# A change to a kernel

A Trainium2 kernel in Tile. Each change is traced through the code before it is run; then its result is given, and at the end why.

## The inputs

From the reference program:

~~~python
D_MODEL = 2048
BATCH = 1
SEQ = 256
DEPTH = 1
N_MEM = 256
HEAD_DIM = 128
N_ATTN_HEADS = 8
ATTN_WIDTH = N_ATTN_HEADS * HEAD_DIM
CONV_CH = D_MODEL // 2
MIX_WIDTH = ATTN_WIDTH + CONV_CH
IN_WIDTH = 3 * ATTN_WIDTH + 2 * CONV_CH
CONV_K = 31
MOBA_BLOCK = 256
MOBA_TOPK = 3
Q_CHUNK = 64
N_BUCKETS = 32
MAX_DISTANCE = 2048
N_CROSS_HEADS = 4
CROSS_HEAD_DIM = 128
CROSS_WIDTH = N_CROSS_HEADS * CROSS_HEAD_DIM
D_FF = 4 * D_MODEL
EPS = 1e-6
kernel_name = "hybrid_moba_conformer_xattn_block"
_drawn_inputs = setup_inputs
def setup_inputs(seed: int = 0) -> dict:
    key = jax.random.key(seed)
    ks = jax.random.split(key, 24)
    f32 = jnp.float32
    nrm = lambda k, shape, s: jax.random.normal(k, shape, f32) * s
    gain = lambda k, shape: 1.0 + 0.02 * jax.random.normal(k, shape, f32)
    L = DEPTH
    return {
        "x": jax.random.normal(ks[0], (BATCH, SEQ, D_MODEL), f32),
        "mem": jax.random.normal(ks[1], (BATCH, N_MEM, D_MODEL), f32),
        "g_mix": gain(ks[2], (L, D_MODEL)),
        "w_in": nrm(ks[3], (L, D_MODEL, IN_WIDTH), D_MODEL ** -0.5),
        "conv_w": nrm(ks[4], (L, CONV_K, CONV_CH), CONV_K ** -0.5),
        "conv_b": nrm(ks[5], (L, CONV_CH), 0.02),
        "conv_ln_g": gain(ks[6], (L, CONV_CH)),
        "conv_ln_b": nrm(ks[7], (L, CONV_CH), 0.02),
        "w_out": nrm(ks[8], (L, MIX_WIDTH, D_MODEL), MIX_WIDTH ** -0.5),
        "rel_bias": nrm(ks[9], (N_BUCKETS, N_ATTN_HEADS), 0.5),
        "g_cross": gain(ks[10], (L, D_MODEL)),
        "g_mem": gain(ks[11], (L, D_MODEL)),
        "wq_c": nrm(ks[12], (L, D_MODEL, CROSS_WIDTH), D_MODEL ** -0.5),
        "wk_c": nrm(ks[13], (L, D_MODEL, CROSS_WIDTH), D_MODEL ** -0.5),
        "wv_c": nrm(ks[14], (L, D_MODEL, CROSS_WIDTH), D_MODEL ** -0.5),
        "wo_c": nrm(ks[15], (L, CROSS_WIDTH, D_MODEL), CROSS_WIDTH ** -0.5),
        "g_mlp": gain(ks[16], (L, D_MODEL)),
        "w1": nrm(ks[17], (L, D_MODEL, D_FF), D_MODEL ** -0.5),
        "w2": nrm(ks[18], (L, D_FF, D_MODEL), D_FF ** -0.5),
        "g_final": gain(ks[19], (D_MODEL,)),
    }
def setup_inputs(seed=0):
    import zlib
    import numpy as np
    out = dict(_drawn_inputs(seed))
    spreads = {}
    factors = {'g_mix': 5.311,
     'conv_b': 3.026,
     'conv_ln_g': 5.439,
     'conv_ln_b': 6.724,
     'g_cross': 8.0,
     'g_mem': 8.0,
     'g_mlp': 10.147,
     'g_final': 8.443}
    for name, (base, spread) in spreads.items():
        noise = np.random.default_rng([zlib.crc32(name.encode()), seed]).standard_normal(out[name].shape)
        drawn = base * np.exp(spread * noise) if base else spread * noise
        out[name] = __import__('jax').numpy.asarray(drawn.astype(out[name].dtype))
    for name, factor in factors.items():
        out[name] = (out[name] * factor).astype(out[name].dtype)
    return out
~~~

## The kernel

This version passes the check below.

~~~python
import math
from contextlib import ExitStack
import concourse.bass as bass
import concourse.tile as tile
from concourse import mybir
from concourse.masks import make_identity
from concourse._compat import with_exitstack
F32 = mybir.dt.float32
F32R = mybir.dt.float32r
AF = mybir.ActivationFunctionType
OP = mybir.AluOpType
AX = mybir.AxisListType
P = 128
T = 256
D = 2048
KT = D // P
CONV_CH = 1024
CONV_K = 31
N_HEADS = 8
N_CROSS = 4
N_BUCKETS = 32
MAX_DISTANCE = 2048
EPS = 1e-6
SCALE = 128 ** -0.5
MASK = -1.0e30
U0, V0, QK0, MK0, MV0, WOUT0, WQ0, WO0, MLP0, NSTEP = 0, 16, 24, 40, 44, 48, 64, 68, 72, 200
G_MIX, G_CROSS, G_MEM, G_MLP, CB, LG, LB, CW = 0, 16, 32, 48, 64, 72, 80, 88
NPAR = CW + 8 * CONV_K
RAW_BUFS = 4
SPLIT_BUFS = 3
AHEAD = 2
WOUT_ORDER = [(0, 0), (1, 0), (2, 0), (0, 1), (1, 1), (2, 1), (3, 0), (3, 1)]
STEP_US = 5.25
PARTED = {2: (3, 7, 11), 6: (24, 28, 32), 24: (3, 7, 11), 50: (3, 7, 11), 77: (24, 28, 32),
          104: (3, 7, 11), 136: (3, 7, 11), 168: (3, 7, 11)}
WARM = 14
ROOM = 128
ACT_SHIFT = (0, 0, 96, 96)
S_SHIFT = {"a0": 32, "a1": 32, "c0": 96, "c1": 96}
MIX_STEP = 16
def bucket(d):
    half = N_BUCKETS // 2
    if d < half:
        return d
    b = half + int(math.log(d / half) / math.log(MAX_DISTANCE / half) * (N_BUCKETS - half))
    return min(b, N_BUCKETS - 1)
class Metered:
    def __init__(self, eng):
        self.eng, self.at = eng, 0.0
    def __getattr__(self, name):
        op = getattr(self.eng, name)
        def issue(out, *args, **kw):
            self.at += 0.12 + 1.05e-3 * out.free_size()
            return op(out, *args, **kw)
        return issue
class Bank:
    def __init__(self, ap):
        self.ap = ap
        self.begun = False
@with_exitstack
def tile_hybrid_block(ctx: ExitStack, tc: tile.TileContext, xT, memT, w, par, rel, gfin, out):
    nc = tc.nc
    act, dve, pool, pe = nc.scalar, Metered(nc.vector), nc.gpsimd, nc.tensor
    ctx.enter_context(tc.manual_schedule())
    sb = ctx.enter_context(tc.tile_pool(name="sb", bufs=1))
    ps = ctx.enter_context(tc.tile_pool(name="ps", bufs=1, space=bass.MemoryType.PSUM))
    dr = ctx.enter_context(tc.tile_pool(name="dr", bufs=1, space=bass.MemoryType.DRAM))
    count = [0]
    def nm(s):
        count[0] += 1
        return f"{s}_{count[0]}"
    def ring(shape=(P, 512)):
        return sb.tile(list(shape), F32, tag="ring", name=nm("ring"), bufs=7)
    def small():
        return sb.tile([P, 16], F32, tag="small", name=nm("small"), bufs=4)
    def bank(tag):
        return Bank(ps.tile([P, 512], F32, tag=tag, name=nm(tag), bufs={"mm": 4, "cv": 2, "sm": 2}[tag]))
    def mm(bk, o, lhsT, rhs, stop):
        pe.matmul(o, lhsT=lhsT, rhs=rhs, start=not bk.begun, stop=stop, skip_group_check=True)
        bk.begun = True
    def mm3(bk, o, a, b, stop):
        mm(bk, o, a[0], b[0], False)
        mm(bk, o, a[0], b[1], False)
        mm(bk, o, a[1], b[0], stop)
    ident = sb.tile([P, P], F32, name="ident")
    ones = sb.tile([P, P], F32, name="ones")
    part = sb.tile([P, NPAR], F32, name="part")
    rr = sb.tile([P, 16], F32, name="rr")
    def col(base, i):
        return part[:, base + i:base + i + 1]
    hT = [sb.tile([P, 4, T], F32, tag=f"hT{g}", name=f"hT{g}") for g in range(4)]
    raw, wh, wl = {}, {}, {}
    def load(j):
        if j < NSTEP:
            raw[j] = sb.tile([P, 2048], F32, tag="raw", name=f"raw{j}", bufs=RAW_BUFS)
            if j:
                nc.sync.dma_start(raw[j], w[j])
    nc.sync.dma_start(part[:, 0:CB], par[:, 0:CB])
    load(0)
    for i in range(4):
        act.dma_start(hT[0][:, i, :], xT[:, i, :])
        nc.sync.dma_start(raw[0][:, i * 512:(i + 1) * 512], w[0, :, i * 512:(i + 1) * 512])
    for g in range(1, 4):
        nc.sync.dma_start(hT[g], xT[:, 4 * g:4 * g + 4, :])
        load(g)
    nc.sync.dma_start(part[:, CB:], par[:, CB:])
    relt = sb.tile([8, N_BUCKETS], F32, name="relt")
    nc.sync.dma_start(relt, rel)
    pool.memset(ones, 1.0)
    make_identity(nc, ident)
    act.activation(rr[:, 14:15], ones[:, 0:1], AF.Copy)
    warm = bank("sm")
    for i in range(WARM):
        pe.transpose(warm.ap[:, (i % 4) * P:(i % 4 + 1) * P], ones, ident)
    hooks = {}
    def at(place, j, fn, frac=0):
        hooks.setdefault((place, j), []).append((frac, fn))
    def run_hooks(place, j):
        for _, fn in hooks.pop((place, j), []):
            fn()
    def split_tiles(j):
        first = MIX_STEP if V0 <= j < QK0 or MV0 <= j < WOUT0 else 0
        for x, d in (("wh", wh), ("wl", wl)):
            d[j] = sb.tile([P, 2048 + ROOM], F32R, tag=x, name=f"{x}{j}", bufs=SPLIT_BUFS)[:, first:first + 2048]
    def split_high(j):
        if j < NSTEP:
            split_tiles(j)
            act.activation(wh[j], raw[j], AF.Copy)
    def on_pool(j):
        return 8 <= j < WOUT0 and j % 7 == 4
    def split_low(j):
        if j < NSTEP:
            if on_pool(j):
                for i in range(4):
                    s = slice(i * 512, (i + 1) * 512)
                    pool.tensor_sub(wl[j][:, s], raw[j][:, s], wh[j].bitcast(F32)[:, s])
            else:
                dve.tensor_sub(wl[j], raw[j], wh[j].bitcast(F32))
    act_tiles = {}
    def shifted(tag, shift, name=None):
        t = sb.tile([P, 8 * T + ROOM], F32R, tag=tag, name=nm(name or tag))
        return tuple(t[:, shift + i * 4 * T:shift + (i + 1) * 4 * T].rearrange("p (a b) -> p a b", a=4)
                     for i in range(2))
    def new_act(g):
        act_tiles[g] = shifted(f"act{g}", (ACT_SHIFT[g] + MIX_STEP) % ROOM)
    def split_act(g, src, gain, i):
        hi, lo = act_tiles[g]
        c = col(gain, 4 * g + i)
        act.activation(hi[:, i, :], src[:, i, :], AF.Copy, scale=c)
        dve.scalar_tensor_tensor(lo[:, i, :], src[:, i, :], c, hi.bitcast(F32)[:, i, :],
                                 op0=OP.mult, op1=OP.subtract)
    def split_act_group(g, src, gain):
        new_act(g)
        for i in range(4):
            split_act(g, src, gain, i)
    def act_pair(kt):
        hi, lo = act_tiles[kt // 4]
        return hi[:, kt % 4, :], lo[:, kt % 4, :]
    class Stats:
        def __init__(self, n, eps):
            self.n, self.eps, self.acc = n, eps, None
        def add(self, src, eng):
            if self.acc is None:
                self.acc = sb.tile([P, 2, T], F32, tag="acc512", name=nm("acc512"))
                act.activation(self.acc, src, AF.Square)
            else:
                sq = ring((P, 2, T))
                act.activation(sq, src, AF.Square)
                eng.tensor_tensor(self.acc, self.acc, sq, op=OP.add)
        def group(self, src, eng):
            self.add(src[:, 0:2, :], eng)
            self.add(src[:, 2:4, :], eng)
        def fold(self):
            dve.tensor_tensor(self.acc[:, 0, :], self.acc[:, 0, :], self.acc[:, 1, :], op=OP.add)
        def totals(self):
            bk = bank("sm")
            for t in range(2):
                mm(bk, bk.ap[:, t:t + 1], self.acc[:, 0, t * P:(t + 1) * P], ones[:, 0:1], True)
            self.tot = bk.ap
        def chain(self, r):
            rsqrt(self.tot[:, 0:2], r, 2, self.n, self.eps)
    def rsqrt(tot, r, k, n, eps):
        s = small()
        v, y, a = s[:, 0:k], s[:, k:2 * k], s[:, 2 * k:3 * k]
        dve.tensor_scalar(v, tot, 1.0 / n, eps, op0=OP.mult, op1=OP.add)
        act.activation(y, v, AF.Sqrt)
        dve.reciprocal(y, y)
        dve.tensor_tensor(a, v, y, op=OP.mult)
        dve.tensor_tensor(a, a, y, op=OP.mult)
        dve.tensor_scalar(a, a, -0.5, 1.5, op0=OP.mult, op1=OP.add)
        dve.tensor_tensor(r, y, a, op=OP.mult)
    def spread(r):
        bk = bank("sm")
        for t in range(2):
            pe.transpose(bk.ap[:, t * P:(t + 1) * P], r[:, t:t + 1].to_broadcast([P, P]), ident)
        rb = sb.tile([P, T], F32, tag="Rb", name=nm("Rb"), bufs=2)
        act.copy(rb, bk.ap[:, :T])
        return rb
    def twice(rb):
        return rb.unsqueeze(1).to_broadcast([P, 2, T])
    def pair(ap):
        return ap.rearrange("p (a b) -> p a b", a=2)
    r_x, r_m, r_ln, r_1, r_2, rs_1 = (rr[:, 2 * i:2 * i + 2] for i in range(6))
    dram_rev = dr.tile([8, P * 383], F32, name="dram_rev")
    bias = sb.tile([P, 8, T], F32, tag="acc0", name="bias")
    def make_bias():
        rev = sb.tile([P, 2, T + CONV_K - 1], F32, tag="hp", name="rev", bufs=4)
        rev = rev.rearrange("p a b -> p (a b)")[0:8, 0:512]
        pool.memset(rev[:, 0:384], MASK)
        d = 0
        while d < T:
            e = d
            while e + 1 < T and bucket(e + 1) == bucket(d):
                e += 1
            b = bucket(d)
            pool.tensor_copy(rev[:, 255 - e:256 - d], relt[:, b:b + 1].to_broadcast([8, e - d + 1]))
            d = e + 1
        return rev
    def spread_bias():
        act.dma_start(dram_rev.rearrange("h (p j) -> h p j", p=P),
                      rev[:, 0:383].unsqueeze(1).to_broadcast([8, P, 383]))
    def load_bias():
        nc.sync.dma_start(bias, bass.AP(tensor=dram_rev.tensor, offset=dram_rev.offset + 127,
                                        ap=[[382, P], [P * 383, 8], [1, T]]))
    pe_units = {}
    def weight_stationary(j, banks, kg, acts, kts=4, cols=512, last=None):
        units = []
        nf = cols // P
        for i in range(kts):
            def unit(i=i):
                for m in range(nf):
                    s = slice(i * cols + m * P, i * cols + (m + 1) * P)
                    bk = banks[m // 2]
                    o = bk.ap[:, (m % 2) * T:(m % 2 + 1) * T]
                    hi, lo = acts(kg * 4 + i)
                    h, l = wh[j][:, s], wl[j][:, s]
                    for n, (a, b) in enumerate(((h, hi), (h, lo), (l, hi))):
                        stop = last and i == kts - 1 and n == 2
                        if 3 * (nf * i + m) + n in PARTED.get(j, ()):
                            mm(bk, o[:, 0:64], a, b[:, 0:64], False)
                            mm(bk, o[:, 64:], a, b[:, 64:], stop)
                        else:
                            mm(bk, o, a, b, stop)
            units.append(unit)
        return units
    def act_stationary(j, banks, kg, acts, last, ts=(0, 1), kts=4):
        units = []
        for i in range(kts):
            def unit(i=i):
                hi, lo = acts(kg * 4 + i)
                for t in ts:
                    s = slice(t * P, (t + 1) * P)
                    c = slice(i * 512, (i + 1) * 512)
                    mm3(banks[t], banks[t].ap, (hi[:, s], lo[:, s]), (wh[j][:, c], wl[j][:, c]),
                        last and i == kts - 1)
            units.append(unit)
        return units
    def block(j0, n, kind, acts, evac, place="pre", lag=0, tag="mm"):
        banks = []
        def open_banks():
            banks.extend([bank(tag), bank(tag)])
        for k in range(n):
            def make(k=k):
                if k == 0:
                    open_banks()
                return kind(j0 + k, banks, k, acts, last=(k == n - 1))
            pe_units[j0 + k] = make
        at(place, j0 + n + lag, lambda: evac(banks))
    st_x = Stats(D, EPS)
    RB = {}
    def split_both(j, g):
        new_act(g)
        split_tiles(j)
        for i in range(4):
            s = slice(i * 512, (i + 1) * 512)
            split_act(g, hT[g], G_MIX, i)
            act.activation(wh[j][:, s], raw[j][:, s], AF.Copy)
            dve.tensor_sub(wl[j][:, s], raw[j][:, s], wh[j].bitcast(F32)[:, s])
    split_both(0, 0)
    split_both(1, 1)
    for g in range(4):
        at("late", 2 + g // 2, lambda g=g: st_x.group(hT[g], dve))
    at("late", 4, st_x.fold)
    at("mid", 5, st_x.totals, 3)
    at("mid", 5, lambda: st_x.chain(r_x), 3)
    def spread_x():
        RB["x"] = spread(r_x)
        RB["qk"] = sb.tile([P, 2, T], F32, name="RbS")
        act.activation(RB["qk"][:, 0, :], RB["x"], AF.Copy, scale=SCALE)
        act.copy(RB["qk"][:, 1, :], RB["x"])
    at("mid", 6, spread_x, 1)
    background = []
    hp = {}
    csum = [None]
    def conv_ops(i):
        cv = [None]
        def begin():
            cv[0] = [bank("cv").ap[:, 0:T], bank("cv").ap[:, 0:T]]
        def tap(c, j):
            if c == 0 and j == 0:
                begin()
            src = hp[i][:, c, j:j + T]
            wc = col(CW, (2 * i + c) * CONV_K + j)
            if j == 0:
                dve.tensor_scalar(cv[0][c], src, wc, None, op0=OP.mult)
            else:
                dve.scalar_tensor_tensor(cv[0][c], src, wc, cv[0][c], op0=OP.mult, op1=OP.add)
        def evac():
            for c in range(2):
                act.activation(hp[i][:, c, CONV_K - 1:], cv[0][c], AF.Identity, bias=col(CB, 2 * i + c))
            done = hp[i][:, :, CONV_K - 1:]
            if i == 1:
                csum[0] = sb.tile([P, 2, T], F32, tag="acc512", name="csum")
                pool.tensor_add(csum[0], hp[0][:, :, CONV_K - 1:], done)
            elif i > 1:
                pool.tensor_add(csum[0], csum[0], done)
            return True
        for j in range(CONV_K):
            for c in range(2):
                background.append(lambda c=c, j=j: tap(c, j))
        background.append(evac)
    def evac_u(i, banks):
        hp[i] = sb.tile([P, 2, T + CONV_K - 1], F32, tag="hp", name=f"hp{i}", bufs=4)
        pool.memset(hp[i][:, :, 0:CONV_K - 1], 0.0)
        for c in range(2):
            t = ring((P, 2, T))
            dve.tensor_tensor(t, pair(banks[c].ap), twice(RB["x"]), op=OP.mult)
            act.activation(t[:, 1, :], t[:, 1, :], AF.Sigmoid)
            pool.tensor_mul(hp[i][:, c, CONV_K - 1:], t[:, 0, :], t[:, 1, :])
        conv_ops(i)
    for i in range(4):
        block(U0 + 4 * i, 4, weight_stationary, act_pair, lambda b, i=i: evac_u(i, b), lag=3 if i == 0 else 0)
    memraw = []
    st_m = Stats(D, EPS)
    MIX = ["a0", "a1", "c0", "c1"]
    def load_mem():
        for g in range(4):
            if g % 2 == 0:
                both = sb.tile([P, 8 * T + ROOM], F32, tag=f"mix{MIX[2 + g // 2]}", name=f"mem{g}")
            t = both[:, (g % 2) * 4 * T:(g % 2 + 1) * 4 * T].rearrange("p (a b) -> p a b", a=4)
            nc.sync.dma_start(t, memT[:, 4 * g:4 * g + 4, :])
            memraw.append(t)
    rev = make_bias()
    at("early", 8, spread_bias)
    at("early", 20, load_bias)
    at("early", 5, load_mem)
    for g in range(4):
        at("pre", 8 + g, lambda g=g: st_m.group(memraw[g], pool))
    at("late", 13, st_m.fold)
    at("mid", 15, st_m.totals, 2)
    at("mid", 15, lambda: st_m.chain(r_m), 2)
    def spread_m():
        RB["m"] = spread(r_m)
    at("mid", 16, spread_m, 2)
    for g in range(4):
        at("pre", (38, 39, 40, 42)[g], lambda g=g: split_act_group(g, memraw[g], G_MEM))
    vv = [None]
    def evac_v(b, banks):
        if b == 0:
            vv[0] = sb.tile([P, 2, 1024], F32, tag="acc1", name="vv")
        for t in range(2):
            act.activation(vv[0][:, t, b * 512:(b + 1) * 512], banks[t].ap, AF.Copy, scale=r_x[:, t:t + 1])
    for b in range(2):
        block(V0 + 4 * b, 4, act_stationary, act_pair, lambda bk, b=b: evac_v(b, bk))
    mix = {}
    def mix_tiles(key):
        if key not in mix:
            mix[key] = shifted(f"mix{key}", (S_SHIFT[key] + MIX_STEP) % ROOM)
        return mix[key]
    def evac_split(dst, i, src):
        hi, lo = dst
        act.activation(hi[:, i, :], src, AF.Copy)
        dve.tensor_sub(lo[:, i, :], src, hi.bitcast(F32)[:, i, :])
    def self_attention(b):
        st = {}
        s0 = QK0 + 4 * b + 4
        heads = (2 * b, 2 * b + 1)
        def evac_qk(banks):
            for h, bk in zip(heads, banks):
                st["qk", h] = ring((P, 2, T))
                dve.tensor_tensor(st["qk", h], pair(bk.ap), RB["qk"], op=OP.mult)
        def scores():
            for h in heads:
                bk = bank("sm")
                q, k = st["qk", h][:, 0, :], st["qk", h][:, 1, :]
                mm(bk, bk.ap[:, 0:P], q[:, 0:P], k[:, 0:P], True)
                mm(bk, bk.ap[:, P:3 * P], q[:, P:T], k, True)
                st["s", h] = bk.ap
        def softmax_a():
            for h in heads:
                pr, s = ring(), small()
                st["p", h], st["z", h] = pr, s
                for t, (lo, hi), bs in ((0, (0, P), bias[:, h, P:T]), (1, (P, 3 * P), bias[:, h, :])):
                    dve.tensor_tensor_reduce(pr[:, lo:hi], in0=st["s", h][:, lo:hi], in1=bs, scale=1.0,
                                             scalar=MASK, op0=OP.add, op1=OP.max, accum_out=s[:, t:t + 1])
                dve.tensor_scalar(s[:, 2:4], s[:, 0:2], -1.0, None, op0=OP.mult)
        def softmax_b():
            for h in heads:
                pr, s = st["p", h], st["z", h]
                for t, (lo, hi) in ((0, (0, P)), (1, (P, 3 * P))):
                    act.activation(pr[:, lo:hi], pr[:, lo:hi], AF.Exp, bias=s[:, 2 + t:3 + t],
                                   accum_out=s[:, 4 + t:5 + t])
        def softmax_c():
            for h in heads:
                pr, s = st["p", h], st["z", h]
                dve.reciprocal(s[:, 6:8], s[:, 4:6])
                for t, (lo, hi) in ((0, (0, P)), (1, (P, 3 * P))):
                    act.activation(pr[:, lo:hi], pr[:, lo:hi], AF.Copy, scale=s[:, 6 + t:7 + t])
        def transposes():
            for h in heads:
                bk = bank("sm")
                for i in range(3):
                    pe.transpose(bk.ap[:, i * P:(i + 1) * P], st["p", h][:, i * P:(i + 1) * P], ident)
                st["t", h] = ring()
                act.copy(st["t", h][:, 0:3 * P], bk.ap[:, 0:3 * P])
        def values():
            for h in heads:
                bk = bank("sm")
                c = slice(h * P, (h + 1) * P)
                mm(bk, bk.ap[:, 0:T], vv[0][:, 0, c], st["t", h][:, 0:T], False)
                mm(bk, bk.ap[:, P:T], vv[0][:, 1, c], st["t", h][:, T:3 * P], True)
                st["o", h] = bk.ap[:, 0:T]
        def evac_o():
            for h in heads:
                evac_split(mix_tiles(MIX[h // 4]), h % 4, st["o", h])
        block(QK0 + 4 * b, 4, weight_stationary, act_pair, evac_qk, place="early")
        at("post", s0, scores)
        at("pre", s0 + 1, softmax_a)
        at("late", s0 + 1, softmax_b)
        at("late", s0 + 1, softmax_c)
        at("mid", s0 + 4, transposes, 2)
        at("post", s0 + 4, values)
        at("pre", s0 + 5, evac_o)
    for b in range(4):
        self_attention(b)
    kv = [None, None, None]
    def evac_mk(banks):
        kvt = sb.tile([P, 2048], F32, tag="acc1", name="kvt")
        kv[0] = kvt[:, 0:1024].rearrange("p (a b) -> p a b", a=4)
        kv[1] = kvt[:, 1024:2048].rearrange("p (a b) -> p a b", a=2)
        for n in range(2):
            dve.tensor_tensor(kv[0][:, 2 * n:2 * n + 2, :], pair(banks[n].ap), twice(RB["m"]), op=OP.mult)
    def evac_mv(banks):
        for t in range(2):
            act.activation(kv[1][:, t, :], banks[t].ap, AF.Copy, scale=r_m[:, t:t + 1])
    block(MK0, 4, weight_stationary, act_pair, evac_mk)
    block(MV0, 4, act_stationary, act_pair, evac_mv)
    ln = {}
    st_c = Stats(CONV_CH, EPS)
    def body(i):
        return hp[i][:, :, CONV_K - 1:]
    def ln_mean():
        while background:
            background.pop(0)()
        bk = bank("sm")
        for i in range(2):
            mm(bk, bk.ap[:, 0:T], ones, csum[0][:, i, :], i == 1)
        ln["mean"] = bk.ap[:, 0:T]
    def ln_center():
        m = sb.tile([P, T], F32, tag="Rb", name="mean", bufs=2)
        act.activation(m, ln["mean"], AF.Copy, scale=-1.0 / CONV_CH)
        for i in range(4):
            dve.tensor_tensor(body(i), body(i), twice(m), op=OP.add)
        ln["sq"] = [sb.tile([P, 2, T], F32, tag="acc512", name="lnacc")] + [ring((P, 2, T)) for _ in range(3)]
        for i in range(4):
            act.activation(ln["sq"][i], body(i), AF.Square)
    def ln_sum():
        st_c.acc = ln["sq"][0]
        for i in range(1, 4):
            dve.tensor_tensor(st_c.acc, st_c.acc, ln["sq"][i], op=OP.add)
        st_c.fold()
    def ln_scale(i):
        y = body(i)
        dve.tensor_tensor(y, y, twice(RB["ln"]), op=OP.mult)
        sg, z = ring((P, 2, T)), ring((P, 2, T))
        for c in range(2):
            ct = 2 * i + c
            act.activation(sg[:, c, :], y[:, c, :], AF.Sigmoid, scale=col(LG, ct), bias=col(LB, ct))
            act.activation(z[:, c, :], y[:, c, :], AF.Identity, scale=col(LG, ct), bias=col(LB, ct))
        ln[i] = sg, z
    def ln_silu(i):
        sg, z = ln[i]
        dve.tensor_tensor(z, z, sg, op=OP.mult)
        hi, lo = mix_tiles(MIX[2 + i // 2])
        s = slice(2 * (i % 2), 2 * (i % 2) + 2)
        act.activation(hi[:, s, :], z, AF.Copy)
        dve.tensor_sub(lo[:, s, :], z, hi.bitcast(F32)[:, s, :])
    LN0 = 46
    at("mid", LN0, ln_mean, 2)
    at("post", LN0, ln_center)
    at("late", LN0 + 1, ln_sum)
    at("mid", LN0 + 2, st_c.totals, 3)
    at("mid", LN0 + 2, lambda: st_c.chain(r_ln), 3)
    def spread_ln():
        RB["ln"] = spread(r_ln)
    at("mid", LN0 + 3, spread_ln, 2)
    for i in range(4):
        at("pre", LN0 + 4 + i, lambda i=i: ln_scale(i))
        at("late", LN0 + 4 + i, lambda i=i: ln_silu(i))
    st_1 = Stats(D, EPS)
    def mix_pair(half):
        def acts(kt):
            t = mix[MIX[2 * half + kt // 4]]
            return t[0][:, kt % 4, :], t[1][:, kt % 4, :]
        return acts
    def add_residual(g, banks):
        for n in range(2):
            d = hT[g][:, 2 * n:2 * n + 2, :]
            dve.tensor_tensor(d, pair(banks[n].ap), d, op=OP.add)
    wout_banks = {}
    j = WOUT0
    for b, half in WOUT_ORDER:
        for kg in range(2):
            def make(j=j, b=b, half=half, kg=kg):
                if half == 0 and kg == 0:
                    wout_banks[b] = [bank("cv" if b == 2 else "mm"), bank("cv" if b == 2 else "mm")]
                return weight_stationary(j, wout_banks[b], kg, mix_pair(half), last=half == 1 and kg == 1)
            pe_units[j] = make
            j += 1
        if half == 1:
            def evac(b=b):
                add_residual(b, wout_banks[b])
                split_act_group(b, hT[b], G_CROSS)
                st_1.group(hT[b], dve if b == 3 else pool)
                if b == 3:
                    st_1.fold()
            at("early" if b == 3 else "pre", j, evac)
    at("post", WQ0, st_1.totals)
    def chain_1():
        st_1.chain(r_1)
        dve.tensor_scalar(rs_1, r_1, SCALE, None, op0=OP.mult)
    at("early", WQ0 + 1, chain_1)
    cx = {}
    cx_o = []
    def wq_units(h):
        def make():
            bk = cx["bank", h] = bank("cv")
            o = bk.ap[:, 0:T]
            j = WQ0 + h
            def unit(g):
                def go():
                    for i in range(4):
                        kt = 4 * g + i
                        s = slice(kt * P, (kt + 1) * P)
                        mm3(bk, o, (wh[j][:, s], wl[j][:, s]), act_pair(kt), kt == KT - 1)
                return go
            return [unit(g) for g in range(4)]
        return make
    def cx_q(h):
        cx["q", h] = ring()
        dve.tensor_copy(cx["q", h][:, 0:T], cx["bank", h].ap[:, 0:T])
    def cx_s(h):
        bk = bank("sm")
        for t in range(2):
            mm(bk, bk.ap[:, t * T:(t + 1) * T], cx["q", h][:, t * P:(t + 1) * P], kv[0][:, h, :], True)
        s, pr = small(), ring((P, 2, T))
        cx["p", h], cx["z", h] = pr, s
        sc = pair(bk.ap)
        dve.tensor_reduce(s[:, 0:2], sc, axis=AX.X, op=OP.max)
        dve.scalar_tensor_tensor(s[:, 2:4], s[:, 0:2], -1.0, rs_1, op0=OP.mult, op1=OP.mult)
        for t in range(2):
            act.activation(pr[:, t, :], sc[:, t, :], AF.Exp, bias=s[:, 2 + t:3 + t], scale=rs_1[:, t:t + 1],
                           accum_out=s[:, 4 + t:5 + t])
        dve.reciprocal(s[:, 6:8], s[:, 4:6])
        for t in range(2):
            dve.tensor_scalar(pr[:, t, :], pr[:, t, :], s[:, 6 + t:7 + t], None, op0=OP.mult)
    def cx_t(h):
        bk = bank("sm")
        for m in range(2):
            for t in range(2):
                pe.transpose(bk.ap[:, m * T + t * P:m * T + (t + 1) * P], cx["p", h][:, t, m * P:(m + 1) * P], ident)
        cx["t", h] = ring((P, 2, T))
        act.copy(cx["t", h], pair(bk.ap))
    def cx_v(h):
        bk = bank("sm")
        for m in range(2):
            mm(bk, bk.ap[:, 0:T], kv[1][:, m, h * P:(h + 1) * P], cx["t", h][:, m, :], m == 1)
        cx["o", h] = bk.ap[:, 0:T]
    def cx_e(h):
        if not cx_o:
            mix.clear()
            cx_o.append(mix_tiles("a0"))
        evac_split(cx_o[0], h, cx["o", h])
    for h in range(N_CROSS):
        pe_units[WQ0 + h] = wq_units(h)
        at("early", WQ0 + h + 1, lambda h=h: cx_q(h))
        if h < 3:
            at("mid", WQ0 + h + 1, lambda h=h: cx_s(h), 3 if h == 0 else 2)
        if h < 2:
            at("mid", WQ0 + h + 2, lambda h=h: cx_t(h), 2)
            at("post", WQ0 + h + 2, lambda h=h: cx_v(h))
            at("early", WQ0 + h + 3, lambda h=h: cx_e(h))
    wo_banks = {}
    st_2 = Stats(D, EPS)
    def wo_split0():
        both = [sb.tile([P, 8 * T + ROOM], F32R, tag=f"mix{k}", name=nm("wo0")) for k in ("a1", "c0")]
        mix_hi = [t[:, S_SHIFT[k]:S_SHIFT[k] + 1024] for t, k in zip(both, ("a1", "c0"))]
        mix_lo = [t[:, S_SHIFT[k] + 1024:S_SHIFT[k] + 2048] for t, k in zip(both, ("a1", "c0"))]
        cx["wo0"] = (mix_hi, mix_lo)
        for i in range(2):
            s = slice(i * 1024, (i + 1) * 1024)
            act.activation(mix_hi[i], raw[WO0][:, s], AF.Copy)
        for i in range(2):
            s = slice(i * 1024, (i + 1) * 1024)
            dve.tensor_sub(mix_lo[i], raw[WO0][:, s], mix_hi[i].bitcast(F32))
    def wo_unit(b, k):
        def go():
            if b not in wo_banks:
                wo_banks[b] = [bank("cv" if b == 2 else "mm"), bank("cv" if b == 2 else "mm")]
            banks = wo_banks[b]
            rhs = (cx_o[0][0][:, k, :], cx_o[0][1][:, k, :])
            for m in range(4):
                if b == 0:
                    s = slice((k % 2) * 512 + m * P, (k % 2) * 512 + (m + 1) * P)
                    lhs = (cx["wo0"][0][k // 2][:, s], cx["wo0"][1][k // 2][:, s])
                else:
                    s = slice(k * 512 + m * P, k * 512 + (m + 1) * P)
                    lhs = (wh[WO0 + b][:, s], wl[WO0 + b][:, s])
                bk = banks[m // 2]
                mm3(bk, bk.ap[:, (m % 2) * T:(m % 2 + 1) * T], lhs, rhs, k == 3)
        return go
    U = wo_unit
    wo_plan = {
        68: [lambda: cx_t(2), U(0, 0), lambda: cx_s(3), U(0, 1), lambda: cx_v(2), U(1, 0), lambda: cx_e(2)],
        69: [U(1, 1), lambda: cx_t(3), U(0, 2), lambda: cx_v(3), U(1, 2), lambda: cx_e(3)],
        70: [U(0, 3), U(1, 3), U(2, 0), U(2, 1)],
        71: [U(2, 2), U(2, 3), U(3, 0), U(3, 1), U(3, 2), U(3, 3)],
    }
    for jj, plan in wo_plan.items():
        pe_units[jj] = lambda plan=plan: plan
    def wo_split(b):
        split_act_group(b, hT[b], G_MLP)
    def wo_add(b):
        add_residual(b, wo_banks[b])
    def wo_turn():
        wo_add(0)
        split(71)
        wo_add(1)
        wo_split(0)
        split(72)
    at("post", 70, wo_turn)
    at("early", 72, lambda: wo_split(1))
    at("early", 73, lambda: wo_add(2))
    at("early", 73, lambda: wo_split(2))
    at("early", 74, lambda: wo_add(3))
    at("early", 74, lambda: wo_split(3))
    at("late", 72, lambda: st_2.group(hT[0], pool))
    at("late", 73, lambda: st_2.group(hT[1], pool))
    at("late", 73, lambda: st_2.group(hT[2], pool))
    at("late", 74, lambda: st_2.group(hT[3], dve))
    at("late", 75, st_2.fold)
    at("mid", 76, st_2.totals, 2)
    at("mid", 76, lambda: st_2.chain(r_2), 2)
    def spread_2():
        RB["2"] = spread(r_2)
    at("mid", 77, spread_2, 1)
    sT = {}
    acc = []
    ssq = sb.tile([P, 32], F32, name="ssq")
    gb = []
    def evac_w1(b, banks):
        sT[b] = shifted(f"mix{MIX[b]}", S_SHIFT[MIX[b]], f"s{b}")
        for n in range(2):
            y, s = ring((P, 2, T)), ring((P, 2, T))
            d = slice(2 * n, 2 * n + 2)
            dve.scalar_tensor_tensor(y, pair(banks[n].ap), 0.0, twice(RB["2"]), op0=OP.max, op1=OP.mult)
            act.activation(s, y, AF.Square)
            act.activation(sT[b][0][:, d, :], y, AF.Square)
            dve.tensor_sub(sT[b][1][:, d, :], s, sT[b][0].bitcast(F32)[:, d, :])
    def s_pair(kt):
        hi, lo = sT[kt // 4]
        return hi[:, kt % 4, :], lo[:, kt % 4, :]
    def transpose_h(t, g):
        if not acc:
            acc.extend(sb.tile([P, D], F32, tag=f"acc{i}", name=f"acc{i}") for i in range(2))
        bk = bank("sm")
        for i in range(4):
            pe.transpose(bk.ap[:, i * P:(i + 1) * P], hT[g][:, i, t * P:(t + 1) * P], ident)
        act.copy(acc[t][:, g * 512:(g + 1) * 512], bk.ap)
    for t in range(2):
        for g in range(4):
            at("mid", MLP0 + 17 + 4 * g + t, lambda t=t, g=g: transpose_h(t, g), 2)
    def load_gfin():
        for c in range(4):
            gt = sb.tile([P, 512], F32, tag=f"hT{c}", name=f"gb{c}")
            nc.sync.dma_start(gt, gfin[c * 512:(c + 1) * 512].partition_broadcast(P))
            gb.append(gt)
    at("early", MLP0 + 40, load_gfin)
    def acc_add(t, cb, bk):
        d = acc[t][:, cb * 512:(cb + 1) * 512]
        dve.tensor_tensor(d, bk.ap, d, op=OP.add)
    def acc_square(t, cb):
        d = acc[t][:, cb * 512:(cb + 1) * 512]
        act.activation(ring(), d, AF.Square, accum_out=ssq[:, 8 * t + cb:8 * t + cb + 1])
    def prepare_gain():
        for g in gb:
            pool.tensor_scalar(g, g, -0.5, None, op0=OP.mult)
    at("late", MLP0 + 44, prepare_gain)
    def finish(t, bk):
        st = small()
        part_, v, y, a = (st[:, i:i + 1] for i in range(4))
        r = rr[:, 12 + t:13 + t]
        rows = slice(t * P, (t + 1) * P)
        dve.tensor_reduce(v, ssq[:, 8 * t:8 * t + 3], axis=AX.X, op=OP.add)
        dve.tensor_scalar(part_, v, 1.0 / D, EPS, op0=OP.mult, op1=OP.add)
        ends = [acc[t][:, 1536 + i * T:1536 + (i + 1) * T] for i in range(2)]
        for i, d in enumerate(ends):
            dve.tensor_tensor(d, bk.ap[:, i * T:(i + 1) * T], d, op=OP.add)
        for i, d in enumerate(ends):
            act.activation(ring()[:, 0:T], d, AF.Square, accum_out=ssq[:, 8 * t + 3 + i:8 * t + 4 + i])
            pool.tensor_mul(d, d, gb[3][:, i * T:(i + 1) * T])
        for i in range(2):
            dve.scalar_tensor_tensor(part_ if i == 0 else v, ssq[:, 8 * t + 3 + i:8 * t + 4 + i], 1.0 / D, part_,
                                     op0=OP.mult, op1=OP.add)
        act.activation(y, v, AF.Sqrt)
        dve.reciprocal(y, y)
        dve.scalar_tensor_tensor(a, v, y, y, op0=OP.mult, op1=OP.mult)
        dve.scalar_tensor_tensor(r, a, -3.0, y, op0=OP.add, op1=OP.mult)
        for lo, hi, on_act in ((0, 256, False), (1280, 1664, True), (256, 768, False), (1664, 2048, True),
                               (768, 1280, False)):
            d = acc[t][:, lo:hi]
            if on_act:
                act.activation(d, d, AF.Copy, scale=r)
                act.dma_start(out[rows, lo:hi], d)
            else:
                dve.tensor_scalar(d, d, r, None, op0=OP.mult)
                nc.sync.dma_start(out[rows, lo:hi], d)
    def last_units(jc, banks):
        units = []
        for half in range(2):
            o = banks[1].ap[:, half * T:(half + 1) * T]
            for kg in (2, 3):
                def unit(half=half, kg=kg, o=o):
                    for i in range(4):
                        hi, lo = s_pair(kg * 4 + i)
                        c = slice(i * 512 + half * T, i * 512 + (half + 1) * T)
                        mm3(banks[1], o, (hi[:, P:], lo[:, P:]), (wh[jc + kg][:, c], wl[jc + kg][:, c]),
                            kg == 3 and i == 3)
                units.append(unit)
        return units
    for q in range(4):
        j0 = MLP0 + 32 * q
        for b in range(4):
            block(j0 + 4 * b, 4, weight_stationary, act_pair, lambda bk, b=b: evac_w1(b, bk),
                  lag=2 if q == b == 0 else 0)
        for cb in range(4):
            jc = j0 + 16 + 4 * cb
            if q == 3 and cb == 3:
                banks = []
                def first(kg, jc=jc):
                    def make():
                        if kg == 0:
                            banks.extend([bank("mm"), bank("mm")])
                        return act_stationary(jc + kg, banks, kg, s_pair, False)
                    return make
                pe_units[jc] = first(0)
                pe_units[jc + 1] = first(1)
                pe_units[jc + 2] = lambda jc=jc: (
                    act_stationary(jc + 2, banks, 2, s_pair, False, ts=(0,))
                    + act_stationary(jc + 3, banks, 3, s_pair, True, ts=(0,)))
                pe_units[jc + 3] = lambda jc=jc: last_units(jc, banks)
                at("pre", jc + 3, lambda: finish(0, banks[0]))
                at("post", jc + 3, lambda: finish(1, banks[1]))
                continue
            def evac_w2(banks, q=q, cb=cb):
                for t in range(2):
                    acc_add(t, cb, banks[t])
                    if q == 3:
                        acc_square(t, cb)
                        d = acc[t][:, cb * 512:(cb + 1) * 512]
                        pool.tensor_mul(d, d, gb[cb])
            block(jc, 4, act_stationary, s_pair, evac_w2)
    def fill(until):
        while background and dve.at + 0.4 < until:
            if background.pop(0)():
                break
    def split(j):
        if j == WO0:
            wo_split0()
        elif j < 4:
            split_both(j, j)
        else:
            split_high(j)
            split_low(j)
    DELAYED = {70: 68, 71: 70, 72: 70, 73: 71}
    for j in range(NSTEP):
        start = STEP_US * j
        dve.at = max(dve.at, start)
        run_hooks("early", j)
        if j + AHEAD + 2 < NSTEP and j + AHEAD + 2 not in raw:
            load(j + AHEAD + 2)
        k = j + AHEAD
        if k < 4 or k == WO0:
            split(k)
            run_hooks("pre", j)
        else:
            if k not in DELAYED:
                split_high(k)
            run_hooks("pre", j)
            if on_pool(k):
                fill(start + STEP_US + 0.2)
            else:
                fill(start + 2.4)
                dve.at = max(dve.at, start + 1.9)
            if k not in DELAYED:
                split_low(k)
        run_hooks("late", j)
        fill(start + STEP_US + 0.2)
        units = pe_units[j]()
        mids = sorted(hooks.pop(("mid", j), []), key=lambda x: x[0])
        for i, u in enumerate(units):
            while mids and mids[0][0] <= i:
                mids.pop(0)[1]()
            u()
        for _, fn in mids:
            fn()
        run_hooks("post", j)
        for k, place in DELAYED.items():
            if place == j and k not in wh:
                split(k)
    assert not hooks, list(hooks)
def weight_chunks(np, w_in, wk, wv, w_out, wq, wo, w1, w2):
    chunks = []
    def put(cols, rows):
        a = cols[rows]
        chunks.append(a.reshape(-1, P, a.shape[1]).transpose(1, 0, 2).reshape(P, 2048))
    def rows(g):
        return slice(g * 512, (g + 1) * 512)
    for i in range(4):
        c = np.concatenate([w_in[:, base + ct * P:base + (ct + 1) * P]
                            for ct in (2 * i, 2 * i + 1) for base in (3072, 4096)], axis=1)
        for g in range(4):
            put(c, rows(g))
    for b in range(2):
        for g in range(4):
            put(w_in[:, 2048 + b * 512:2048 + (b + 1) * 512], rows(g))
    for b in range(4):
        c = np.concatenate([w_in[:, base + h * P:base + (h + 1) * P]
                            for h in (2 * b, 2 * b + 1) for base in (0, 1024)], axis=1)
        for g in range(4):
            put(c, rows(g))
    for c in (wk, wv):
        for g in range(4):
            put(c, rows(g))
    for b, half in WOUT_ORDER:
        for g in range(2):
            put(w_out[:, b * 512:(b + 1) * 512], rows(2 * half + g))
    for h in range(N_CROSS):
        put(wq[:, h * P:(h + 1) * P], slice(None))
    for b in range(4):
        put(wo[:, b * 512:(b + 1) * 512], slice(None))
    for q in range(4):
        for b in range(4):
            for g in range(4):
                put(w1[:, q * 2048 + b * 512:q * 2048 + (b + 1) * 512], rows(g))
        for cb in range(4):
            for g in range(4):
                put(w2[:, cb * 512:(cb + 1) * 512], rows(4 * q + g))
    return np.stack(chunks)
def kernel(**inputs):
    import numpy as np
    import concourse.bacc as bacc
    from concourse.bass_utils import run_bass_kernel_spmd
    a = {k: np.asarray(v) for k, v in inputs.items()}
    def features(v):
        return np.ascontiguousarray(v.reshape(T, KT, P).transpose(2, 1, 0))
    def cols(v):
        return v.reshape(-1, P).T
    conv_w = a["conv_w"][0].reshape(CONV_K, 8, P).transpose(2, 1, 0).reshape(P, 8 * CONV_K)
    host = {
        "xT": features(a["x"][0]),
        "memT": features(a["mem"][0]),
        "w": weight_chunks(np, a["w_in"][0], a["wk_c"][0], a["wv_c"][0], a["w_out"][0], a["wq_c"][0],
                           a["wo_c"][0], a["w1"][0], a["w2"][0]),
        "par": np.ascontiguousarray(np.concatenate(
            [cols(a["g_mix"][0]), cols(a["g_cross"][0]), cols(a["g_mem"][0]), cols(a["g_mlp"][0]),
             cols(a["conv_b"][0]), cols(a["conv_ln_g"][0]), cols(a["conv_ln_b"][0]), conv_w], axis=1)),
        "rel": np.ascontiguousarray(a["rel_bias"].T),
        "gfin": np.ascontiguousarray(a["g_final"]),
    }
    nc = bacc.Bacc("TRN2", target_bir_lowering=False, num_devices=1, dynamic_dma_scratch_size=1024)
    arrays, args = {}, []
    for name, v in host.items():
        arrays[f"in_{name}_dram"] = v
        args.append(nc.dram_tensor(f"in_{name}_dram", v.shape, mybir.dt.from_np(v.dtype), kind="ExternalInput").ap())
    args.append(nc.dram_tensor("out_0_dram", (T, D), F32, kind="ExternalOutput").ap())
    with tile.TileContext(nc) as tc:
        tile_hybrid_block(tc, *args)
    r = run_bass_kernel_spmd(nc, [arrays], core_ids=[0])
    return r.results[0]["out_0_dram"].reshape(1, T, D)
~~~

## The check

Each version is built for the chip and then run in the instruction-level simulator with its race detector on. The run must end, and the outputs must be finite and agree with the reference within bounds. A version can fail by a data race, a semaphore race, a deadlock, NaN or inf, wrong values, a read of memory that it has not written, or a refusal by the build. The simulator fills memory that was never written with NaN and refuses most reads of bytes that still belong to an earlier tile. Tile gives a tile its slot at its first write; tiles of one tag take their slots in the order in which the code first writes them, while other ready work may be reordered; a deadlock over slots is found when the kernel is built.

## Change 1, to the kernel above

~~~diff
--- before.py
+++ after.py
@@ -31,9 +31,8 @@
 AHEAD = 2
 WOUT_ORDER = [(0, 0), (1, 0), (2, 0), (0, 1), (1, 1), (2, 1), (3, 0), (3, 1)]
 STEP_US = 5.25
-PARTED = {2: (3, 7, 11), 6: (24, 28, 32), 24: (3, 7, 11), 50: (3, 7, 11), 77: (24, 28, 32),
-          104: (3, 7, 11), 136: (3, 7, 11), 168: (3, 7, 11)}
-WARM = 14
+PARTED = {2: (5, 20, 36), 6: (24,), 24: (5,), 50: (3,), 72: (6, 21, 37), 77: (24,), 104: (6,), 136: (6,), 168: (6,)}
+WARM = 27
 ROOM = 128
 ACT_SHIFT = (0, 0, 96, 96)
 S_SHIFT = {"a0": 32, "a1": 32, "c0": 96, "c1": 96}
@@ -351,7 +350,7 @@
     at("mid", 15, lambda: st_m.chain(r_m), 2)
     def spread_m():
         RB["m"] = spread(r_m)
-    at("mid", 16, spread_m, 2)
+    at("mid", 18, spread_m, 2)
     for g in range(4):
         at("pre", (38, 39, 40, 42)[g], lambda g=g: split_act_group(g, memraw[g], G_MEM))
     vv = [None]
@@ -428,9 +427,9 @@
         at("pre", s0 + 1, softmax_a)
         at("late", s0 + 1, softmax_b)
         at("late", s0 + 1, softmax_c)
-        at("mid", s0 + 4, transposes, 2)
-        at("post", s0 + 4, values)
-        at("pre", s0 + 5, evac_o)
+        at("mid", s0 + 3, transposes, 2)
+        at("post", s0 + 3, values)
+        at("pre", s0 + 4, evac_o)
     for b in range(4):
         self_attention(b)
     kv = [None, None, None]
@@ -587,7 +586,7 @@
         if h < 3:
             at("mid", WQ0 + h + 1, lambda h=h: cx_s(h), 3 if h == 0 else 2)
         if h < 2:
-            at("mid", WQ0 + h + 2, lambda h=h: cx_t(h), 2)
+            at("mid", WQ0 + h + 2, lambda h=h: cx_t(h), 3 if h == 0 else 2)
             at("post", WQ0 + h + 2, lambda h=h: cx_v(h))
             at("early", WQ0 + h + 3, lambda h=h: cx_e(h))
     wo_banks = {}
~~~

### Trace

1. The hunks, in order.
 - `PARTED`: changes which matmuls in `weight_stationary` are cut into 64 + 192 columns, and adds step 72. It touches "mm" PSUM banks and their start flags.
 - `WARM` 14 → 27: adds transposes into one "sm" bank.
 - `spread_m`: mid 16 → mid 18. One "sm" bank, one "Rb" tile.
 - Attention: `transposes`, `values` and `evac_o` each move one step earlier. "sm" banks, ring tiles, `vv`, mix tiles a0/a1.
 - `cx_t(0)`: at mid 66, index 2 → 3. "sm" and ring order against `cx_s(1)`.

2. `PARTED` indices. The key is `3 * (nf * i + m) + n` with nf = 4 and i in 0..3, so it runs 0..47. The largest value used is 37. Steps 2 and 6 lie in U blocks, 24 is the first QK step, 50 is w_out (b=1, half 0, kg 0), and 72, 77, 104, 136, 168 are w1 steps. All of these use `weight_stationary`, so every entry takes effect.
 Decoding: 5 is i=0, m=1, n=2; 20 is i=1, m=2, n=2; 36 is i=3, m=0, n=0; 24 is i=2, m=0, n=0; 3 is m=1, n=0; 21 is i=1, m=3, n=0; 37 is i=3, m=0, n=1.
 None carries a stop: 36 and 37 have n other than 2. Had one done so, the second half would pass it on.

3. Index 6 is new in kind: i=0, m=2, n=0, the first matmul of `banks[1]`, since steps 72, 104, 136 and 168 each open a block. Does cutting a bank's first matmul lose the start flag for columns 64..255?
 The trip: `mm(bk, o[:, 0:64], a, b[:, 0:64], False)` has `start=not bk.begun` = True, then `begun` becomes True. `mm(bk, o[:, 64:], ...)` issues with start False.
 The Trainium skill's PSUM page says that a first_mm matmul clears the bits over the whole 2 KiB bank on the quadrants written, whichever bytes it writes. Both pieces write 128 partitions, so columns 64..255 have clear bits and the second piece overwrites. Next, n=1 (index 7) adds on all 256 columns, whose bits are now set. m=3 (index 9) writes columns 256..511 without start and overwrites too.
 Were the start piece issued second there would be a loss. As written, the start piece goes first on one engine, and matmuls run in program order. Closed.

4. Operands of the pieces: `b[:, 64:]` has 192 columns and `o[:, 64:]` has 192. 64 and 192 are even, within one bank, at 4-byte-aligned starts. Both the high and the low act tiles are F32R, as is the stationary. Legal.

5. `WARM = 27`: `(i % 4) * P` stays within 512 columns. Inputs `ones` and `ident` are written by Pool before. One engine writes the bank and nothing reads it. The next "sm" users are `totals` and `chain` at mid 5. The writes end before that bank is handed on. Closed.

6. `spread_m` at mid 18. Step 18 is in V0 (16..23), `act_stationary`, four units, so index 2 exists. It reads `r_m`, written by `chain(r_m)` at mid 15. The only reader of `RB["m"]` is `evac_mk` at pre 44, so the name exists in time.
 "Rb" has two slots, in write order x (6), m (18), mean (post 46), ln (49), 2 (77). x is last read by `evac_u(3)` at pre 16 and `RB["qk"]` is a copy. m is last read at 44, and ln takes its slot at 49. "sm": `totals` of st_m at 15, then this, then scores at post 28. No collision.

7. Attention hook times. `s0 = QK0 + 4 * b + 4` gives 28, 32, 36, 40. `scores` post s0, `softmax_a` pre s0+1, `softmax_b/c` late s0+1 stay. `transposes` now falls at mid 31, 35, 39, 43; `values` at post 31, 35, 39, 43; `evac_o` at pre 32, 36, 40, 44.
 Are probabilities ready? `softmax_c` for b=0 is emitted late 29, before mid 31. `st["t"]` is made at mid 31 and read at post 31; `st["o"]` is made at post 31 and read at pre 32. `vv` is complete at pre 24. Every dictionary key is set before its use. Steps 31, 35, 39 and 43 each have four units, so index 2 is met.

8. "sm" with two banks, b=0: scores take both at post 28, and `softmax_a` releases them at pre 29. Transposes take the two at mid 31, freed by the `act.copy` following each. `values` takes both at post 31, freed by `evac_o` at pre 32. The next scores, at post 32, come afterwards in the code. Thus no bank request precedes the emission of its releaser, which is looser than before, when values and the next scores shared one post step. No cycle.

9. Does `evac_o` at pre 32 block ACT or DVE in a loop? Before it, ACT has `split_high(34)`, whose wh slot (3 buffers) frees when PE finishes step 31, which precedes `values` on PE. `values` waits on the ACT copies at mid 31, already ahead in the ACT queue. PE at step 32 needs splits of 32, issued during step 30. At pre 40 `split_act_group(2)` runs first and waits on act2's readers at step 38, also ahead of values at 39. No edge points back.

10. `vv` against `kvt`, both tag acc1. `evac_mk` runs at pre 44. Hooks at pre 44 run in registration order: `evac_o` for b=3, then `evac_mk`. The last read of `vv` is `values` at post 43, before `kvt`'s first write in the code. The slot passes cleanly.

11. Ring, 7 buffers: per block the order is now qk, qk, p, p, t, t, then the next qk pair at early s0+4. A tile seven later than qk reuses a slot whose reader (`scores`) was four steps earlier; each p is read at mid s0+3 before its slot is due again. Mix a0 is first written at pre 32 and a1 at pre 40; `load_mem` occupies only c0 and c1, so nothing earlier holds those tags.

12. `dve.at` shifts, because `evac_o` is metered one step earlier from step 32 on. This only redistributes `fill`; `ln_mean` drains `background` at mid 46. `csum` in acc512 still comes after st_m's totals at 15 under either pacing, since the pacing before 32 is unchanged. The conv "cv" banks are free before w_out opens them at step 52.

13. `cx_t(0)` at index 3. Mid 66 becomes `cx_s(1)` at unit 2 and `cx_t(0)` at unit 3. "sm" order: totals (64), s0 (65), s1, t0, v0, t1, s2, v1. With two slots, s1 waits for `chain_1` (early 65); t0 for s0's exps (65); v0 for s1's reduce and exps, emitted inside `cx_s(1)`; t1 for t0's copy; s2 for `cx_e(0)` at early 67; v1 for t1's copy. Each releaser is emitted first.
 PE may stall at v0 until ACT does s1's exps, but those need only `cx_q(1)`, PE's own scores and DVE ops already queued. `cx_v(0)` at post 66 reads `cx["t", 0]`, set at unit 3 before post.
 Ring order q0 p0 q1 p1 t0 q2 t1, then p2 on q0's slot and q3 on another, both already read. Closed.

14. Weighing. No hunk changes the arithmetic: cut matmuls keep the accumulation order per column, and moved stages keep their operands. The riskiest new access is index 6, whose second piece writes columns 64..255 with start False; the whole-bank clear by the start piece, with `bk.begun = True` between, closes it. The next is `kvt` over `vv`, closed by `values` at post 43 preceding `evac_mk`. The forecast is that the version passes.

Verdict before the run: it passes the check (chance of passing: 93 in 100).

### Result

The version passed the check. It also gave the right result on a Trainium2 chip.

## Why change 1 passed

A near version deadlocked:

~~~text
DeadlockException: Deadlock detected!
Tile raw39_2386 (needed by I-2387, InstDMACopy from kernel.py::97) is waiting for a slot of tag 'raw' of pool 'sb' (bufs=4); all of that tag's slots are held by raw35_2090, raw36_2156, raw37_2244, raw38_2324.
Tile sm_80_2238 (needed by I-2239, InstMatmult from kernel.py::79) is waiting for a slot of tag 'sm' of pool 'ps' (bufs=2); all of that tag's slots are held by sm_78_2232, sm_79_2235.
If the tiles on a line above must be live at the same time, raise bufs= for their tag or give some of them another tag.
  line 887, in kernel: with tile.TileContext(nc) as tc:
~~~

From that version to this one:

~~~diff
--- before.py
+++ after.py
@@ -32,7 +32,6 @@
 WOUT_ORDER = [(0, 0), (1, 0), (2, 0), (0, 1), (1, 1), (2, 1), (3, 0), (3, 1)]
 STEP_US = 5.25
-PARTED = {2: (3, 7, 11), 6: (24, 28, 32), 24: (3, 7, 11), 50: (3, 7, 11), 77: (24, 28, 32),
-          104: (3, 7, 11), 136: (3, 7, 11), 168: (3, 7, 11)}
-WARM = 14
+PARTED = {2: (5, 20, 36), 6: (24,), 24: (5,), 50: (3,), 72: (6, 21, 37), 77: (24,), 104: (6,), 136: (6,), 168: (6,)}
+WARM = 27
 ROOM = 128
 ACT_SHIFT = (0, 0, 96, 96)
@@ -117,5 +116,5 @@
         hooks.setdefault((place, j), []).append((frac, fn))
     def run_hooks(place, j):
-        for _, fn in sorted(hooks.pop((place, j), []), key=lambda x: x[0]):
+        for _, fn in hooks.pop((place, j), []):
             fn()
     def split_tiles(j):
@@ -352,5 +351,5 @@
     def spread_m():
         RB["m"] = spread(r_m)
-    at("mid", 16, spread_m, 2)
+    at("mid", 18, spread_m, 2)
     for g in range(4):
         at("pre", (38, 39, 40, 42)[g], lambda g=g: split_act_group(g, memraw[g], G_MEM))
@@ -429,7 +428,7 @@
         at("late", s0 + 1, softmax_b)
         at("late", s0 + 1, softmax_c)
-        at("mid", s0 + 4, transposes, 2)
-        at("post", s0 + 4, values, 1)
-        at("pre", s0 + 5, evac_o)
+        at("mid", s0 + 3, transposes, 2)
+        at("post", s0 + 3, values)
+        at("pre", s0 + 4, evac_o)
     for b in range(4):
         self_attention(b)
@@ -588,5 +587,5 @@
             at("mid", WQ0 + h + 1, lambda h=h: cx_s(h), 3 if h == 0 else 2)
         if h < 2:
-            at("mid", WQ0 + h + 2, lambda h=h: cx_t(h), 2)
+            at("mid", WQ0 + h + 2, lambda h=h: cx_t(h), 3 if h == 0 else 2)
             at("post", WQ0 + h + 2, lambda h=h: cx_v(h))
             at("early", WQ0 + h + 3, lambda h=h: cx_e(h))
~~~

The easiest place to break is the two-slot "sm" tag in self-attention: `scores`, `transposes` and `values` each take both banks. The code keeps it safe with `at("post", s0 + 3, values)` and `at("pre", s0 + 4, evac_o)`. For b=0, `values` takes the banks at post 31 and `evac_o` reads them at pre 32. Only then does the next `scores` ask, at post 32.

The near version had `at("post", s0 + 4, values, 1)` and a `run_hooks` sorted by that number. At post 32, `scores` of b=1 therefore ran before `values` of b=0. The message has sm_78 and sm_79 holding both slots and sm_80 waiting for a matmult; likely these are the two score banks and the first `values` bank.

The score banks are released by `softmax_a` at pre 33. `evac_o`, registered earlier for pre 33, stands before it on the Vector queue and needs `values`. That closes the cycle. raw39 likely follows from it: raw35's `split_low` comes after those hooks at step 33.

The original kernel had both at post 32 too, but its unsorted `run_hooks` ran `values` first, in registration order. The rule is from the code and message: a slot's releaser must not queue behind work that needs the slot. `PARTED` holds because the start piece is issued first and, by the Trainium skill's PSUM page, clears the whole bank's bits.

The trace in hindsight. The forecast was right. Step 8 decided it: it placed `values` at post 31 and the next `scores` at post 32, and noted that they formerly "shared one post step". Step 9 checked that `evac_o`, at its new place, does not block the ACT or DVE queue in a loop. Step 5 rested partly on the body of `make_identity`, which is not printed, when it said that Pool writes `ident`. The result settles the doubts on slots and on the cut first matmul for this version, in the simulator and, by the separate chip result, on trn2.

To carry over. When stages that share a two-slot PSUM tag are moved or reordered within a step, check that each new request comes after its releaser in the code, or that the releaser does not queue behind work waiting for that same request.
